# A change to a kernel

A Trainium2 kernel in raw Bass. Each change is traced through the code before it is run; then its result is given, and at the end why.

## The inputs

From the reference program:

~~~python
D_MODEL = 1024
BATCH = 1
SEQ = 2048
DEPTH = 1
DEC_BATCH = 8
DEC_SEQ = 8
PAST_LEN = 16384
PAGE_SIZE = 128
N_META = 16
HEAD_DIM = 64
ATT_HEADS = D_MODEL // HEAD_DIM
KV_HEADS = ATT_HEADS // 4
GQA_GROUP = ATT_HEADS // KV_HEADS
ATT_WIDTH = ATT_HEADS * HEAD_DIM
KV_WIDTH = KV_HEADS * HEAD_DIM
WINDOW = 128
ATT_SCALE = HEAD_DIM ** -0.5
ML_HEADS = 4
ML_WIDTH = D_MODEL
ML_DHEAD = ML_WIDTH // ML_HEADS
CHUNK = 128
ROPE_THETA = 10000.0
RMS_EPS = 1e-6
IN_WIDTHS = (ATT_WIDTH, KV_WIDTH, KV_WIDTH, ATT_WIDTH, ML_WIDTH, ML_WIDTH, ML_WIDTH, ML_WIDTH, ML_WIDTH, ML_HEADS, ML_HEADS, D_MODEL, D_MODEL)
N_IN = sum(IN_WIDTHS)
F_GATE_OFF = sum(IN_WIDTHS[:10])
kernel_name = "hybrid_swa_sink_mlstm_gated_merge_step"
_drawn_inputs = setup_inputs
def setup_inputs(seed: int = 0) -> dict:
    key = jax.random.key(seed)
    ks = jax.random.split(key, 20)
    f32 = jnp.float32
    x_prompt = jax.random.normal(ks[0], (BATCH, SEQ, D_MODEL), f32)
    x_sample = jax.random.normal(ks[1], (DEC_BATCH, DEC_SEQ, D_MODEL), f32)
    cache_win_k = jax.random.normal(ks[2], (DEPTH, DEC_BATCH, WINDOW, KV_HEADS, HEAD_DIM), f32)
    cache_win_v = jax.random.normal(ks[3], (DEPTH, DEC_BATCH, WINDOW, KV_HEADS, HEAD_DIM), f32)
    cache_meta_k = jax.random.normal(ks[4], (DEPTH, DEC_BATCH, N_META, KV_HEADS, HEAD_DIM), f32)
    cache_meta_v = jax.random.normal(ks[5], (DEPTH, DEC_BATCH, N_META, KV_HEADS, HEAD_DIM), f32)
    state_C = 0.05 * jax.random.normal(ks[6], (DEPTH, DEC_BATCH, ML_HEADS, ML_DHEAD, ML_DHEAD), f32)
    state_n = 0.1 * jnp.abs(jax.random.normal(ks[7], (DEPTH, DEC_BATCH, ML_HEADS, ML_DHEAD), f32))
    state_m = jax.random.normal(ks[8], (DEPTH, DEC_BATCH, ML_HEADS), f32)
    meta_tokens = jax.random.normal(ks[9], (N_META, D_MODEL), f32)
    g_pre = 1.0 + 0.05 * jax.random.normal(ks[10], (DEPTH, D_MODEL), f32)
    w_in = jax.random.normal(ks[11], (DEPTH, D_MODEL, N_IN), f32) * (D_MODEL ** -0.5)
    b_in = 0.02 * jax.random.normal(ks[12], (DEPTH, N_IN), f32)
    b_in = b_in.at[:, F_GATE_OFF:F_GATE_OFF + ML_HEADS].add(jnp.linspace(3.0, 6.0, ML_HEADS, dtype=f32))
    sinks = 0.5 * jax.random.normal(ks[13], (DEPTH, ATT_HEADS), f32)
    w_pa = jax.random.normal(ks[14], (DEPTH, ATT_WIDTH, D_MODEL), f32) * (ATT_WIDTH ** -0.5)
    w_pb = jax.random.normal(ks[15], (DEPTH, ML_WIDTH, D_MODEL), f32) * (ML_WIDTH ** -0.5)
    w_out = jax.random.normal(ks[16], (DEPTH, D_MODEL, D_MODEL), f32) * (D_MODEL ** -0.5)
    g_post = 1.0 + 0.05 * jax.random.normal(ks[17], (DEPTH, D_MODEL), f32)
    return {"x_prompt": x_prompt, "x_sample": x_sample,
            "cache_win_k": cache_win_k, "cache_win_v": cache_win_v,
            "cache_meta_k": cache_meta_k, "cache_meta_v": cache_meta_v,
            "state_C": state_C, "state_n": state_n, "state_m": state_m,
            "meta_tokens": meta_tokens, "g_pre": g_pre, "w_in": w_in, "b_in": b_in, "sinks": sinks,
            "w_pa": w_pa, "w_pb": w_pb, "w_out": w_out, "g_post": g_post}
def setup_inputs(seed=0):
    import zlib
    import numpy as np
    out = dict(_drawn_inputs(seed))
    spreads = {}
    factors = {'sinks': 8.0}
    for name, (base, spread) in spreads.items():
        noise = np.random.default_rng([zlib.crc32(name.encode()), seed]).standard_normal(out[name].shape)
        drawn = base * np.exp(spread * noise) if base else spread * noise
        out[name] = __import__('jax').numpy.asarray(drawn.astype(out[name].dtype))
    for name, factor in factors.items():
        out[name] = (out[name] * factor).astype(out[name].dtype)
    return out
~~~

## The kernel

This version passes the check below. Parts that the changes do not touch are left out, as marked.

~~~python
from contextlib import ExitStack
import numpy as np
import concourse.bass as bass
from concourse import mybir
F32 = mybir.dt.float32
F32R = mybir.dt.float32r
ACT = mybir.ActivationFunctionType
ALU = mybir.AluOpType
AX_X = mybir.AxisListType.X
P = 128
D = 1024
KT = D // P
SEQ = 2048
NMETA = 16
NB = 8
DT = 8
S0 = 64
# ... lines 18 to 20 left out
KVH = 4
# ... lines 22 to 25 left out
MH = 4
MD = 256
JD = MD // P
NPT = SEQ // P
NT = NPT + 1
# ... lines 31 to 35 left out
C_VA = C_KA + KVH * HD
C_ZA = C_VA + KVH * HD
# ... lines 38 to 42 left out
C_IF = C_ZM + D
C_GA = C_IF + 2 * MH
# ... lines 45 to 50 stand in the diff
    return [("w_in", c, i * P) for i, c in enumerate(cols)]
def attn_base(n):
# ... lines 53 to 58 left out
def all_chunks():
    chunks, ml, at = [], [], []
# ... lines 61 to 75 left out
    last = np.where(r < NMETA, NMETA - 1, np.where(r < S0, r, S0 + DT * sample_of(r) + DT - 1))
# ... lines 77 to 143 left out
def load_chunk(eng, k, c):
    m, col, _ = k.chunks[c]
# ... lines 146 to 149 left out
    slot = staged(k, c)
    done = k.stage_landed[stage_slot(k, c)]
# ... lines 152 to 157 left out
def run_steps(eng, passes, slot):
    for a in range(passes):
        m0 = NT * a
        head = 3 if a == 0 else 1
        for t in range(head):
            slot(a, t, m0 + t, (m0 + t) % 2, (m0 + t) // 2)
        with eng.Fori(0, (NPT - 1 - head) // 2) as i:
            for t in (head, head + 1):
                m = m0 + t
                slot(a, 2 * i + t, 2 * i + m, m % 2, i + m // 2)
        for t in (NPT - 1, NPT):
            slot(a, t, m0 + t, (m0 + t) % 2, (m0 + t) // 2)
def all_steps(passes, slot):
    for a in range(passes):
        for t in range(NT):
            slot(a, t, NT * a + t, (NT * a + t) % 2, (NT * a + t) // 2)
def is_first(x, bound):
    return isinstance(x, int) and x < bound
def is_last(t):
    return isinstance(t, int) and t == NPT
def prompt_rows(x, t):
    return x[0, (t - 1) * P:t * P] if isinstance(t, int) else x[0, bass.ds((t - 1) * P, P)]
def prelude(nc, k):
    with ExitStack() as ctx:
        def sb(name, shape):
            return ctx.enter_context(nc.sbuf_tensor(name, shape, F32))
        def pb(name):
            return ctx.enter_context(nc.psum_tensor(name, [P, 512], F32))
        def sem(name):
            return k.sem(name)
# ... lines 188 to 226 left out
        p_a = pb("p_a")
        p_b = pb("p_b")
# ... lines 229 to 240 left out
        h_lo = sem("h_lo")
        h_hi = sem("h_hi")
# ... lines 243 to 440 left out
        def _(pe):
# ... lines 442 to 490 left out
            T.matmul(p_b[:, L_M0:L_M0 + MH], seqrow[:, :], smb[:, :], start=True, stop=True).then_inc(g_pe, 1)
# ... lines 492 to 494 left out
            T.transpose(p_a[0:MH * NT, 0:P], k.nm_col[:, :, :], k.ident[:, :]).then_inc(g_pe, 1)
# ... lines 496 to 498 left out
            T.matmul(p_a[:, 384:416], k.ones[:, :], dsel[:, :, :], start=True, stop=True).then_inc(g_pe, 1)
            pe.wait_ge(g_ac, 3)
            T.transpose(p_b[0:MH * NT, 256:256 + P], k.a_col, k.ident[:, :]).then_inc(g_pe, 1)
# ... lines 502 to 507 left out
def act_split_h(nc, k, n, u, landed, projected):
    nc.scalar.wait_ge(k.h_in[u], landed)
    if projected is not None:
        nc.scalar.wait_ge(*projected)
    nc.scalar.activation(k.h_hi[:, u], k.h_raw[:, u], ACT.Copy).then_inc(k.h_hi_ready, 1)
def pool_split_h(nc, k, n, u, projected):
    nc.gpsimd.wait_ge(k.h_hi_ready, n + 1)
    if projected is not None:
# ... lines 516 to 523 stand in the diff
    return last
def mlstm(nc, k):
    A, B, C = 0, 2 * MD, 4 * MD
    with ExitStack() as ctx:
        def sb(name, shape, dt=F32):
            return ctx.enter_context(nc.sbuf_tensor(name, shape, dt))
        def pb(name):
            return ctx.enter_context(nc.psum_tensor(name, [P, 512], F32))
        def sem(name):
            return k.sem(name)
# ... lines 534 to 537 left out
        to = sb("ml_to", [P, MD])
# ... lines 539 to 542 left out
        qkt = sb("ml_qkt", [P, 2 * JD, P])
        qat = sb("ml_qat", [P, JD, P])
        wlog = sb("ml_wlog", [P, P])
        wexp = sb("ml_wexp", [P, P])
        wqk = sb("ml_wqk", [P, P])
        kw = sb("ml_kw", [P, MD])
        cn = sb("ml_cn", [P, 2, JD, MD + 1])
# ... lines 550 to 556 stand in the diff
        nrow = sb("ml_nrow", [NB * MH + MH, MD])
        p_a, p_b, p_c, p_t = pb("ml_pa"), pb("ml_pb"), pb("ml_pc"), pb("ml_pt")
        p_s, p_n, p_u = pb("ml_ps"), pb("ml_pn"), [pb("ml_pu0"), pb("ml_pu1")]
        proj_a, proj_b, proj_c = sem("proj_a"), sem("proj_b"), sem("proj_c")
        qk_ready, vo_ready, z_ready = sem("qk_ready"), sem("vo_ready"), sem("z_ready")
# ... lines 562 to 566 left out
        kw_ready, n_done, u_done, um_done = sem("kw_ready"), sem("n_done"), sem("u_done"), sem("um_done")
        c_ready, den_step, y_ready, y_tr, yt_ready = (sem("c_ready"), sem("den_step"), sem("y_ready"), sem("y_tr"),
                                                      sem("yt_ready"))
# ... lines 570 to 575 stand in the diff
        c_out, n_tr, n_row = sem("c_out"), sem("n_tr"), sem("n_row")
        prep_in, prep_hi, prep_lo, prep_dif = sem("prep_in"), sem("prep_hi"), sem("prep_lo"), sem("prep_dif")
        prep_out = [sem("prep_out0"), sem("prep_out1")]
# ... lines 579 to 584 stand in the diff
            if n < 1 or unit >= N_PASS * KH:
                return ()
            return range(N_PAIR * unit + 2 * part, N_PAIR * unit + (2, 4, 7)[part])
        def split_plan(h, t, part):
            if not isinstance(t, int) or t < NPT - 1:
                return []
            plan = {(NPT - 1, "b"): (0, 1), (NPT - 1, "c"): (2, 3), (NPT - 1, "end"): (4, 5, 6, 7), (NPT, "b"): (8, 9)}
# ... lines 592 to 599 stand in the diff
                              k.b_in[0:1, c + h * MD:c + (h + 1) * MD].to_broadcast([P, MD])).then_inc(bias_in[h % 2], 16)
        @block.sync
        def _(sp):
# ... lines 603 to 620 left out
            def slot(h, t, n, u, half):
                if isinstance(t, int) and t == 0:
                    if h + 1 < MH:
                        if h >= 1:
                            sp.wait_ge(z_ready, NT * h)
# ... lines 626 to 630 left out
                for c in prepared(n - 1):
                    store_prep(c)
                    if c % N_PAIR == N_PAIR - 1 and c + 1 < N_PAIR * N_PASS * KH:
                        load_prep(c // N_PAIR + 1)
                if not is_first(n, 1):
# ... lines 636 to 638 left out
                    sp.dma_start(y_dram(ph, pt), yt[:, 1 - u]).then_inc(y_out[1 - u], 16)
                if not (isinstance(n, int) and n + 2 > last_n):
                    load_rows(n + 2, u)
                if isinstance(n, int) and n == 2:
                    for dst, src in ((k.o_s_wk, k.cache_win_k), (k.o_s_wv, k.cache_win_v)):
                        sp.dma_start(dst[0, :, 0:WIN - DT].rearrange("b w h d -> b (w h d)"),
                                     src[0, :, DT:WIN].rearrange("b w h d -> b (w h d)")).then_inc(shift_out, 16)
# ... lines 646 to 652 stand in the diff
                        sp.dma_start(k.o_s_c[0, b, h].rearrange("(j p) e -> p j e", p=P),
                                     cs[:, b, :, 0:MD]).then_inc(cs_out, 16)
# ... lines 655 to 658 left out
            def y_dram(h, t):
                j = KT + JD * h
                if isinstance(t, int):
                    return k.y_t[t, :, j:j + JD, :]
                return k.y_t[bass.ds(t, 1), :, j:j + JD, :].rearrange("a p j n -> (a p) j n")
            all_steps(MH, slot)
            sp.wait_ge(yt_ready, last_n + 1)
            sp.dma_start(y_dram(MH - 1, NPT), yt[:, last_n % 2]).then_inc(y_out[last_n % 2], 16)
# ... lines 667 to 674 left out
            for s in prep_out:
                sp.wait_ge(s, 16 * N_PAIR * N_PASS * KH // 2)
        @block.scalar
        def _(act):
            for c in (8, 9):
                act_split_chunk(nc, k, c)
            def slot(h, t, n, u, half):
# ... lines 682 to 699 left out
                act.wait_ge(z_ready, n + 1)
# ... lines 701 to 704 left out
                if not is_first(n, 1):
                    act.wait_ge(y_tr, n)
                    if not is_first(n, 3):
                        act.wait_ge(y_out[1 - u], 16 * (half if u else half - 1))
# ... lines 709 to 715 left out
                act_split_h(nc, k, n + 2, u, 16 * (half + 2), (proj_c, n + 1))
                splits(h, t, "end")
            def splits(h, t, part):
                for block_free, count, c in split_plan(h, t, part):
                    act.wait_ge(block_free, count)
                    act_split_chunk(nc, k, c)
            run_steps(act, MH, slot)
            act.wait_ge(y_tr, last_n + 1)
            act.wait_ge(y_out[last_n % 2], 16 * (last_n // 2))
            nc.scalar.activation(yt[:, last_n % 2], p_c[:, MD:2 * MD].rearrange("p (j c) -> p j c", c=P),
# ... lines 726 to 732 stand in the diff
                                   k.state_C[0, b, h].rearrange("(j p) e -> p j e", p=P)).then_inc(cs_in, 16)
# ... lines 734 to 740 stand in the diff
                    prepare(c)
            def prepare(c):
                G = nc.gpsimd
                unit, i = c // N_PAIR, c % N_PAIR
# ... lines 745 to 750 left out
                elif slot == T3:
# ... lines 752 to 768 left out
        def _(dve):
# ... lines 770 to 779 left out
            def evict_b(h, n, u):
# ... lines 781 to 785 left out
                V.tensor_tensor(o[:, u], p_b[:, MD:2 * MD], bias[:, h % 2, B + MD:C], ALU.add).then_inc(vo_ready, 1)
            def evict_c(h, n, u):
                dve.wait_ge(proj_c, n + 1)
                V.tensor_tensor(z[:, u], p_c[:, 0:MD], bias[:, h % 2, C:C + MD], ALU.add).then_inc(z_ready, 1)
# ... lines 790 to 792 left out
            def slot(h, t, n, u, half):
                tile0 = isinstance(t, int) and t == 0
                last = isinstance(t, int) and t == NPT
                more = not (last and h == MH - 1)
                hn = h + 1 if last else h
# ... lines 798 to 803 left out
                if not is_first(n, 1):
                    dve.wait_ge(n_done, n)
                    dve.wait_ge(wexp_ready, n)
                V.tensor_tensor(qat[:, :, :], qkt[:, 0:JD, :], rows[:, u, 1, :].unsqueeze(1).to_broadcast([P, JD, P]),
                                ALU.mult).then_inc(qat_ready, 1)
                V.scalar_tensor_tensor(out=wlog[:, :], in0=rows[:, u, 0, :], scalar=k.g_col[:, h, tc],
                                       in1=k.lmask[:, 0 if tile0 else 1, :], op0=ALU.add,
                                       op1=ALU.min).then_inc(wlog_ready, 1)
# ... lines 812 to 820 stand in the diff
                V.scalar_tensor_tensor(out=zo[:, :], in0=to[:, :], scalar=1.0, in1=z[:, u], op0=ALU.add,
                                       op1=ALU.mult).then_inc(zo_ready, 1)
                dve.wait_ge(s_done, n + 1)
                dve.wait_ge(wexp_ready, n + 1)
                V.scalar_tensor_tensor(out=wqk[:, :], in0=p_s[:, 2 * P:3 * P], scalar=MD ** -0.5, in1=wexp[:, :],
                                       op0=ALU.mult, op1=ALU.mult).then_inc(wqk_ready, 1)
                dve.wait_ge(zo_ready, n + 1)
                V.scalar_tensor_tensor(out=gate[:, :], in0=tz[:, :], scalar=1.0, in1=zo[:, :], op0=ALU.add,
                                       op1=ALU.mult).then_inc(gate_ready, 1)
                splits(h, t, "c")
                if more:
                    evict_c(hn, n + 1, 1 - u)
                if tile0:
                    if h >= 2:
                        dve.wait_ge(c_out, 16 * (h - 1))
                    dve.wait_ge(um_done, h + 1)
# ... lines 837 to 858 stand in the diff
                dve.wait_ge(den_step, 3 * n + 1)
                V.tensor_tensor(den[:, 1:2], p_n[:, MD:MD + 1], den[:, 0:1], ALU.max).then_inc(den_step, 1)
# ... lines 861 to 864 left out
                if not is_first(n, 1):
# ... lines 866 to 872 stand in the diff
                        q = V.scalar_tensor_tensor(out=cn[:, h % 2, j, :], in0=cn[:, h % 2, j, :],
                                                   scalar=k.al_col[:, h, tc], in1=p_u[j][:, 0:MD + 1],
                                                   op0=ALU.mult, op1=ALU.add)
                    q.then_inc(c_ready, 1)
                if last:
# ... lines 878 to 888 stand in the diff
                    dve_split_chunk(nc, k, c)
            run_steps(dve, MH, slot)
# ... lines 891 to 893 left out
        def _(pe):
            T = nc.tensor
# ... lines 896 to 915 stand in the diff
                for j in range(JD):
                    q = T.transpose(p_c[:, MD + j * P:MD + (j + 1) * P], y[:, j * P:(j + 1) * P], k.ident[:, :])
                q.then_inc(y_tr, 1)
            block_a(0, 0, 0, True)
            block_b(0, 0, 0, True)
            block_c(0, 0, 0, True)
            def slot(h, t, n, u, half):
                tile0 = isinstance(t, int) and t == 0
                last = isinstance(t, int) and t == NPT
# ... lines 925 to 931 stand in the diff
                pe.wait_ge(qk_ready, n + 1)
                for j in range(2 * JD):
# ... lines 934 to 940 stand in the diff
                for j in range(JD):
                    q = T.matmul(p_s[:, 2 * P:3 * P], qkt[:, JD + j, :], qkt[:, j, :], start=(j == 0), stop=(j == JD - 1))
                q.then_inc(s_done, 1)
# ... lines 944 to 950 stand in the diff
                    pe.wait_ge(y_ready, n)
                if tile0:
# ... lines 953 to 956 left out
                for j in range(JD):
                    T.matmul(p_n[:, 0:MD + 1], qat[:, j, :], cn[:, h % 2, j, :], start=(j == 0), stop=False)
                T.matmul(p_n[:, 0:MD + 1], wqk[:, :], k.vaug[:, u, :], start=False, stop=True).then_inc(n_done, 1)
                pe.wait_ge(kw_ready, n + 1)
                pe.wait_ge(cs_ready, NB * (h + 1))
# ... lines 962 to 969 stand in the diff
                for j in range(JD):
# ... lines 971 to 1010 stand in the diff
def attention(nc, k):
# ... lines 1012 to 1015 left out
    with ExitStack() as ctx:
        def sb(name, shape, dt=F32):
            return ctx.enter_context(nc.sbuf_tensor("at_" + name, shape, dt))
        def pb(name):
            return ctx.enter_context(nc.psum_tensor("at_bank_" + name, [P, 512], F32))
        def sem(name):
            return k.sem("at_" + name)
# ... lines 1023 to 1073 left out
        p_a, p_b, p_t = pb("pa"), pb("pb"), pb("pt")
# ... lines 1075 to 1077 left out
        proj_a, proj_b = sem("proj_a"), sem("proj_b")
        qkv_ready, z_ready, rab_ready, rot_ready, bias_in = (sem("qkv_ready"), sem("z_ready"), sem("rab_ready"),
# ... lines 1080 to 1082 left out
                                                            sem("exp_ready"), sem("es_ready"))
# ... lines 1084 to 1091 stand in the diff
                                                                sem("vm_ready"), sem("smm_ready"))
        PE_N, DVE_N, ACT_N = 9, 15, 8
        last_m = KVH * NT - 1
# ... lines 1095 to 1100 left out
        def _(sp):
            def load_bias(a):
                for c, width, at in ((C_QA, W, QC), (C_KA, HD, KC), (C_VA, HD, VC), (C_ZA, W, ZC)):
                    src = k.b_in[0:1, c + a * width:c + (a + 1) * width]
                    sp.dma_start(bias[:, a % 2, at:at + width], src.to_broadcast([P, width])).then_inc(bias_in, 16)
# ... lines 1106 to 1125 left out
            def slot(a, t, m, u, half):
                nxt = isinstance(t, int) and t >= NPT - 1
                load_h(sp, k, BASE + m + 2, u, t - (NPT - 1) + (a + 1) // KVH if nxt else t + 2, True)
                if isinstance(t, int) and t == 0 and a + 1 < KVH:
                    sp.wait_ge(z_ready, m + 1)
# ... lines 1131 to 1135 left out
                if not is_first(m, 1):
                    prev = (a - 1, NPT) if isinstance(t, int) and t == 0 else (a, t - 1)
                    sp.wait_ge(yt_ready, m)
                    sp.dma_start(y_dram(*prev), yt[:, 1 - u]).then_inc(y_out[1 - u], 16)
                if isinstance(t, int) and t == 0 and a + 1 == KVH:
                    sp.wait_ge(k.w_lo_ready, len(k.chunks))
                    sp.wait_ge(k.w_hi_ready, len(k.chunks))
                    sp.wait_ge(proj_a, m)
                    sp.wait_ge(proj_b, m)
# ... lines 1145 to 1156 stand in the diff
                        sp.dma_start(om[0, 0, :, a], kvo[0:NMETA, j]).then_inc(kv_out, 16)
                        for b in range(NB):
                            sp.dma_start(osm[0, b, WIN - DT:, a], kvo[S0 + DT * b:S0 + DT * (b + 1), j]).then_inc(kv_out, 16)
                    if a + 1 < KVH:
                        load_chunk(sp, k, k.AT[a] + 5 + STG)
                if isinstance(t, int) and t == NPT:
                    sp.wait_ge(kvo_ready, 4 * a + 4)
                    for j, o in enumerate((k.o_p_wk, k.o_p_wv)):
                        sp.dma_start(o[0, 0, :, a], kvo[:, j]).then_inc(kv_out, 16)
# ... lines 1166 to 1174 stand in the diff
        @block.gpsimd
        def _(pool):
            nc.gpsimd.memset(vs[:, :, :], 0.0).then_inc(setup, 1)
            nc.gpsimd.memset(kt[:, :], 0.0).then_inc(setup, 1)
            nc.gpsimd.memset(smm[:, :, :], 0.0).then_inc(setup, 1)
            pool.wait_ge(setup, 3)
            def keep_v(a, t, m, u):
# ... lines 1182 to 1184 left out
                if isinstance(m, int) and m % NT == 0 and m:
                    pool.wait_ge(kvo_ready, 4 * a)
                v = qkv[:, VC:ZC]
                nc.gpsimd.tensor_tensor(vs[:, key_slot(a, u), :], v, k.ones[:, 0:HD], ALU.mult).then_inc(v_ready, 1)
            keep_v(0, 0, 0, 0)
            def slot(a, t, m, u, half):
                last = isinstance(t, int) and t == NPT
                tile0 = isinstance(t, int) and t == 0
                if not (is_last(t) and a == KVH - 1):
                    pool_split_h(nc, k, BASE + m + 2, u, (proj_a, m + 1))
                if tile0 or last:
                    first = 4 * a + (2 if last else 0)
                    if first:
                        pool.wait_ge(kv_out, 16 * (a * (2 * NB + 4) + (2 * NB + 2 if last else 0)))
# ... lines 1199 to 1206 left out
        def _(act):
            def slot(a, t, m, u, half):
                tile0 = isinstance(t, int) and t == 0
# ... lines 1210 to 1274 left out
        def _(dve):
# ... lines 1276 to 1325 left out
            def slot(a, t, m, u, half):
                tile0 = isinstance(t, int) and t == 0
# ... lines 1328 to 1438 left out
        def _(pe):
# ... lines 1440 to 1446 left out
            def block_b(a, m, u, new):
                if new:
                    pe.wait_ge(k.w_hi_ready, k.AT[a] + 5)
                    pe.wait_ge(k.w_lo_ready, k.AT[a] + 5)
                ready(a, m, u, z_ready)
                project(nc, p_b[:, 0:W], k.h_hi[:, u], k.h_lo[:, u], k, attn_base(a) + ZC, W).then_inc(proj_b, 1)
            def block_a(a, m, u):
                ready(a, m, u, qkv_ready)
                project(nc, p_a[:, 0:ZC], k.h_hi[:, u], k.h_lo[:, u], k, attn_base(a), ZC).then_inc(proj_a, 1)
# ... lines 1456 to 1463 left out
            def slot(a, t, m, u, half):
                tile0 = isinstance(t, int) and t == 0
# ... lines 1466 to 1509 left out
                for g in range(GRP):
                    pe.wait_ge(pt_ready, (GRP + 1) * m + g + 1)
                    o = p_o[:, g * HD:(g + 1) * HD]
                    T.matmul(o, pt[:, g, 0:P], vs[:, 0, :], start=(g == 0), stop=False,
                             skip_group_check=True)
# ... lines 1515 to 1520 left out
            def samples(a, m, u):
# ... lines 1522 to 1549 left out
                for i in range(2):
# ... lines 1551 to 1554 left out
                    T.matmul(o[:, cols], spt[:, i, 2 * P:], vs[:, key_slot(a, m % 2), :], start=False, stop=False,
                             skip_group_check=True)
# ... lines 1557 to 1573 left out
N_PASS = 5
GA, PA, GB, PB, OUT = range(N_PASS)
N_ITEM = 1 + NPT // 2
N_PAIR_ITEMS = N_ITEM - 1
N_SINGLE, N_PAIR = 4, 7
# ... lines 1579 to 1621 left out
def block_slots():
    at, spare = [list(range(N_PAIR))], [N_PAIR, N_PAIR + 1]
    for s in range(1, N_PASS):
        old = at[-1]
        at.append([old[FORMER[b]] if b in FORMER else spare[(B11, T1).index(b)] for b in range(N_PAIR)])
        spare = [old[B11], old[B21]]
    return at
SLOT_AT = block_slots()
# ... lines 1630 to 1632 left out
    if slot in SINGLE_SLOT:
# ... lines 1634 to 1636 left out
    if slot in FORMER:
        return last_use(s - 1, FORMER[slot])
    return last_use(s - 2, (B11, B21)[(B11, T1).index(slot)]) if s > 1 else None
def load_count(s, slot):
    at = SLOT_AT[s][slot]
    return (64 if at == 6 else 32) * sum(SLOT_AT[r].count(at) for r in range(1, s + 1))
def load_begins(s, slot, part):
    if slot in FORMER:
        return first_product(N_ITEM * s) + LOAD_AT[slot][part]
    return first_product(N_ITEM * (s - 1) + 2) + 2 * (slot == T1) + part
def load_block(eng, k, s, slot, part, w_rest, landed):
    at = SLOT_AT[s][slot]
    src, rows = k.w_split[s, slot, :, part], slice(KH * part, KH * (part + 1))
    if at == 6:
        for i in range(2):
            eng.dma_start(k.w_all[:, i, rows, 2 * LW:W_COLS].bitcast(F32),
                          src[:, :, i * (LW // 2):(i + 1) * (LW // 2)]).then_inc(landed, 16)
    elif 2 <= at < 6:
        eng.dma_start(k.w_all[:, at % 2, rows, (at // 2 - 1) * LW:(at // 2) * LW].bitcast(F32), src).then_inc(landed, 16)
    else:
        eng.dma_start((k.w_early[:, at, part] if at < 2 else w_rest[:, at - 7, part]).bitcast(F32), src).then_inc(landed, 16)
def tail(nc, k):
    with ExitStack() as ctx:
        def sb(name, shape, dt=F32):
            return ctx.enter_context(nc.sbuf_tensor("tl_" + name, shape, dt))
        def pb(name):
            return ctx.enter_context(nc.psum_tensor("tl_bank_" + name, [P, 512], F32))
        def sem(name):
            return k.sem("tl_" + name)
# ... lines 1666 to 1736 left out
        def c_free(eng, g, row):
# ... lines 1738 to 1746 left out
            elif h // N_ITEM in STORING:
# ... lines 1748 to 1751 left out
        def _(sp):
            def load_weights(s, slot, part):
                if freed_by(s, slot) is not None:
                    sp.wait_ge(prod, freed_by(s, slot))
# ... lines 1756 to 1761 stand in the diff
                src = (k.h_t[t:t + n], k.y_t[t:t + n, :, 0:KT], k.h_t[t:t + n], k.y_t[t:t + n, :, KT:2 * KT],
                       k.m_t[t:t + n])[s]
                sp.dma_start(raw[g % 2][:, 0:n], src.rearrange("a p j n -> p a j n")).then_inc(raw_in[g % 2], 16)
            def load_bias(col):
                sp.dma_start(bias[:, 0:D], k.b_in[0:1, col:col + D].to_broadcast([P, D])).then_inc(bias_in, 16)
            def load_e(g, row):
# ... lines 1768 to 1770 left out
                elif n > 1:
                    sp.wait_ge(scaled[row], n - 1)
                if s == OUT:
                    if t == 0:
                        sp.dma_start(e[S0:P, 0], k.x_sample.rearrange("b t d -> (b t) d")).then_inc(e_in[0], 16)
                    else:
                        sp.dma_start(e[:, row], k.x_prompt[0, (t - 1) * P:t * P]).then_inc(e_in[row], 16)
                else:
                    wait_stored(sp, g - N_ITEM, row)
                    sp.dma_start(e[:, row], (k.ga_t if s == PA else k.gb_t)[t]).then_inc(e_in[row], 16)
# ... lines 1781 to 1811 left out
            for q in range(Q_ALL + 8):
# ... lines 1813 to 1858 left out
                if g is not None and g > N_ITEM * OUT:
                    load_e(g, 0)
                g = ended(q - 5, 1)
                if g is not None and g // N_ITEM == OUT:
                    store(g, 1)
                g = ended(q - 6, 1)
                if g is not None and g // N_ITEM == PB:
                    store(g, 1)
                g = begun(q - 7)
                if g is not None and g > N_ITEM * OUT and not is_single(g):
                    load_e(g, 1)
# ... lines 1870 to 1875 stand in the diff
            def make_sums(g, which):
                n = sums_before(g)
                if g:
                    pool.wait_ge(raw_in[g % 2], raw_count(g))
                if is_single(g):
                    if which == 0:
                        pool.wait_ge(a_lo, split_count(first_product(g - 1) + P5 + 1))
                        G.tensor_tensor(sums[:, 0], raw_block(g, 0, 0), raw_block(g, 0, 1),
                                        ALU.add).then_inc(sums_ready, 1)
                    return
                before, pair_before = first_product(g - 1), g > 0 and not is_single(g - 1)
                if which == 0:
                    if g:
                        pool.wait_ge(a_lo, split_count(before + (P5 if pair_before else 1) + 1))
                    G.tensor_tensor(sums[:, 0], raw_block(g, 1, 0), raw_block(g, 1, 1),
                                    ALU.add).then_inc(sums_ready, 1)
# ... lines 1892 to 1953 left out
        def _(act):
            A = nc.scalar
# ... lines 1956 to 2051 left out
        def _(dve):
            V = nc.vector
            def split_operand(q):
                g, j = N_ITEM * place(q)[0] + place(q)[1], place(q)[2]
                dve.wait_ge(a_hi, split_count(q + 1))
                hi = a_part(q, 0).bitcast(F32)
# ... lines 2058 to 2066 left out
            def evict_single(g, j):
                s, par = g // N_ITEM, g % 2
                bank = (bank_x if j == 3 else bank_z)[par]
# ... lines 2070 to 2158 left out
        def _(pe):
# ... lines 2160 to 2170 left out
            def product(q):
# ... lines 2172 to 2175 left out
                at = SLOT_AT[s][slot]
# ... lines 2177 to 2182 left out
                if is_single(g):
                    bank, fresh = (bank_z if j < 2 else bank_x)[par], j in (0, 2)
# ... lines 2185 to 2188 left out
                else:
                    bank = {P1: bank_x, P2: bank_x, P5: bank_z, P3: bank_z, P6: bank_y, P7: bank_y, P4: bank_y}[j][par]
# ... lines 2191 to 2205 left out
                for t in range(KH):
                    hi, lo = a_part(q, 0)[:, t, :], a_part(q, 1)[:, t, :]
                    T.matmul(bank_of(bank, at), hi, w_row(at, 0, t), start=fresh and t == 0, stop=False,
                             skip_group_check=True)
                    T.matmul(bank_of(bank, at), hi, w_row(at, 1, t), start=False, stop=False, skip_group_check=True)
                    last = T.matmul(bank_of(bank, at), lo, w_row(at, 0, t), start=False, stop=t == KH - 1,
                                    skip_group_check=True)
# ... lines 2213 to 2219 left out
def hybrid_layer(nc, k):
    with ExitStack() as ctx:
        def sb(name, shape, dt=F32):
            return ctx.enter_context(nc.sbuf_tensor(name, shape, dt))
        def sem(name):
            return ctx.enter_context(nc.semaphore(name))
        k.sem = sem
# ... lines 2227 to 2235 left out
        k.gb_t = nc.dram_tensor("gb_t", [NT, P, D], F32).ap()
# ... lines 2237 to 2242 stand in the diff
        with nc.sbuf_tensor("stage", [P, STG, KT, P], F32) as k.stage, nc.sbuf_tensor("prep_raw", [P, 4, LW], F32) as k.prep_raw:
# ... lines 2244 to 2249 left out
        k.h_hi = k.a_all[:, 0].rearrange("p (u i) j n -> p u (i j) n", u=2)
        k.h_lo = k.a_all[:, 1].rearrange("p (u i) j n -> p u (i j) n", u=2)
# ... lines 2252 to 2264 left out
        def sb(name, shape, dt=F32):
            return ctx.enter_context(nc.sbuf_tensor(name, shape, dt))
# ... lines 2267 to 2272 left out
        k.al_smp = sb("al_smp", [P, NB, MH])
        k.n0_col = sb("n0_col", [P, JD, NB * MH])
        k.vaug = sb("vaug", [P, 2, MD + 1])
# ... lines 2276 to 2287 left out
    k.sem = mixer_sem
    with ExitStack() as ctx:
        def sb(name, shape, dt=F32):
            return ctx.enter_context(nc.sbuf_tensor(name, shape, dt))
# ... lines 2292 to 2294 left out
    k.sem = stage_sem
# ... lines 2296 to 2341 left out
~~~

## The check

Each version is built for the chip and then run in the instruction-level simulator with its race detector on. The run must end, and the outputs must be finite and agree with the reference within bounds. A version can fail by a data race, a semaphore race, a deadlock, NaN or inf, wrong values, a read of memory that it has not written, or a refusal by the build. The simulator fills memory that was never written with NaN and refuses most reads of bytes that still belong to an earlier tile. The race detector takes semaphore waits and drains, with what follows from them, as order. Queue order serves between TensorE's matmuls and transposes, except in the row-tile case below; on another engine it does not order a compute instruction's write after an earlier compute instruction's read, whatever the distance. It also counts as data races, when nothing orders them, two engines on one PSUM bank and 32-partition quadrant, reads included; two matmuls from different row tiles of one tiling mode into one bank and quadrant; and two Pool instructions in which different Q7 cores both read or both write the same 16 partitions, the cores being counted from each operand's start partition. A wait on an engine's compute instruction covers its earlier compute instructions. Most reads of SBUF or PSUM bytes last written under another tensor's name are refused, padding included.

## Change 1, to the kernel above

~~~diff
--- before.py
+++ after.py
@@ -45,6 +45,7 @@
 C_GB = C_GA + D
 N_IN = C_GB + D
 W_COLS = 5 * MD
+QZ_DIAG = JD * NB * DT + 2 * DT
 STG = 4
 def mlstm_chunks(h):
     cols = [c + h * MD + j * P for c in (C_QM, C_KM, C_VM, C_OM, C_ZM) for j in range(MD // P)]
@@ -516,8 +517,10 @@
         nc.gpsimd.wait_ge(*projected)
     nc.gpsimd.tensor_tensor(k.h_lo[:, u], k.h_raw[:, u], k.h_hi[:, u].bitcast(F32),
                             ALU.subtract).then_inc(k.h_lo_ready, 1)
-def project(nc, out, hi, lo, k, col, n):
+def project(nc, out, hi, lo, k, col, n, between=None):
     for j in range(KT):
+        if between is not None:
+            between(j)
         nc.tensor.matmul(out, hi[:, j], k.w_hi[:, j, col:col + n], start=(j == 0), stop=False)
         nc.tensor.matmul(out, hi[:, j], k.w_lo[:, j, col:col + n], start=False, stop=False)
         last = nc.tensor.matmul(out, lo[:, j], k.w_hi[:, j, col:col + n], start=False, stop=(j == KT - 1))
@@ -550,7 +553,7 @@
         den = sb("ml_den", [P, 3])
         y = sb("ml_y", [P, MD])
         yt = sb("ml_yt", [P, 2, JD, P])
-        qz = sb("ml_qz", [P, NB, JD, NB * DT])
+        qz = sb("ml_qz", [P, S0 + NB * QZ_DIAG])
         kwz = sb("ml_kwz", [P, NB, MD])
         cs = sb("ml_cs", [P, NB, JD, MD + 1])
         nout = sb("ml_nout", [P, JD, NB * MH + MH])
@@ -570,6 +573,7 @@
         y_out = [sem("y_out0"), sem("y_out1")]
         bias_in = [sem("bias_in0"), sem("bias_in1")]
         qz_ready, kwz_ready, us_done, cs_ready = sem("qz_ready"), sem("kwz_ready"), sem("us_done"), sem("cs_ready")
+        us_half, cs_half = sem("us_half"), sem("cs_half")
         qz_clear = sem("qz_clear")
         ncol_ready, nout_ready = sem("ncol_ready"), sem("nout_ready")
         cs_in, cs_out, shift_out = sem("cs_in"), sem("cs_out"), sem("shift_out")
@@ -579,6 +583,11 @@
         prep_raw = k.prep_raw
         prep_split = k.w_early[:, 1, 1].rearrange("p (u a) n -> p u a n", u=2)
         last_n = MH * NT - 1
+        own_rows = qz[:, S0:].rearrange("p (b x) -> p b x", x=QZ_DIAG)[:, :, 0:JD * NB * DT].rearrange(
+            "p b (j y) -> p b j y", y=NB * DT)[:, :, :, 0:DT]
+        def qz_rows(b, j):
+            at = S0 + (QZ_DIAG - DT) * b + NB * DT * j
+            return qz[:, at:at + NB * DT] if b or j else qz[:, 0:P]
         block = ctx.enter_context(nc.Block())
         def prepared(n):
             unit, part = (n - 1) // 3, (n - 1) % 3
@@ -592,8 +601,6 @@
             chunks = 10 if h + 1 < MH else 5
             return [((proj_a, proj_b, proj_c)[c // 4], NT * (h + 1), k.ML[h] + 10 + c)
                     for c in plan.get((t, part), ()) if c < chunks]
-        def sample_banks(b):
-            return p_u if b % 2 else [p_a, p_b]
         def load_bias(eng, h):
             for i, c in enumerate((C_QM, C_KM, C_VM, C_OM, C_ZM)):
                 eng.dma_start(bias[:, h % 2, i * MD:(i + 1) * MD],
@@ -646,7 +653,7 @@
                 if isinstance(t, int) and t == NPT - 1 and h + 1 < MH:
                     for c in (8, 9):
                         load_chunk(sp, k, k.ML[h] + 10 + c)
-                if isinstance(t, int) and t == 0:
+                if isinstance(t, int) and t == 1:
                     for b in range(NB):
                         c = NB * h + b
                         sp.wait_ge(cs_ready, c + 1)
@@ -726,7 +733,7 @@
                                  ACT.Copy, scale=0.25).then_inc(yt_ready, 1)
         @block.gpsimd
         def _(pool):
-            nc.gpsimd.memset(qz[:, :, :, :], 0.0).then_inc(qz_clear, 1)
+            nc.gpsimd.memset(qz[:, :], 0.0).then_inc(qz_clear, 1)
             def load_states(h):
                 for b in range(NB):
                     pool.dma_start(cs[:, b, :, 0:MD],
@@ -734,7 +741,8 @@
             load_states(0)
             def slot(h, t, n, u, half):
                 pool_split_h(nc, k, n + 2, u, (proj_c, n + 1))
-                if isinstance(t, int) and t == 0 and h + 1 < MH:
+                if isinstance(t, int) and t == 4 and h + 1 < MH:
+                    pool.wait_ge(nout_ready, 2 * h + 1)
                     pool.wait_ge(cs_out, 16 * NB * (h + 1))
                     load_states(h + 1)
                 for c in prepared(n):
@@ -812,9 +820,10 @@
                 if tile0:
                     dve.wait_ge(qat_ready, n + 1)
                     dve.wait_ge(qz_clear, 1)
-                    for b in range(NB):
-                        q = V.tensor_copy(qz[:, b, :, DT * b:DT * (b + 1)], qat[:, :, S0 + DT * b:S0 + DT * (b + 1)])
-                    q.then_inc(qz_ready, 1)
+                    V.tensor_copy(own_rows, qat[:, :, S0:P].rearrange("p j (b t) -> p b j t", t=DT)).then_inc(qz_ready, 1)
+                    if h:
+                        dve.wait_ge(nout_ready, 2 * (h - 1) + 1)
+                    V.tensor_copy(cs[:, :, :, MD], n0_head(h)).then_inc(ncol_ready, 1)
                 if more:
                     evict_b(hn, n + 1, 1 - u)
                 dve.wait_ge(tanh_ready, n + 1)
@@ -837,22 +846,6 @@
                     for j in range(JD):
                         q = V.tensor_copy(cn[:, h % 2, j, :], p_u[j][:, 0:MD + 1])
                     q.then_inc(c_ready, 1)
-                    for b in range(NB):
-                        c = NB * h + b
-                        if b == 0:
-                            for bb in range(2):
-                                ncol(NB * h + bb)
-                        dve.wait_ge(us_done, c + 1)
-                        for j in range(JD):
-                            q = V.scalar_tensor_tensor(out=cs[:, b, j, :], in0=cs[:, b, j, :],
-                                                       scalar=k.al_smp[:, b, h:h + 1],
-                                                       in1=sample_banks(b)[j][:, 0:MD + 1],
-                                                       op0=ALU.mult, op1=ALU.add)
-                        q.then_inc(cs_ready, 1)
-                        if b + 2 < NB:
-                            ncol(c + 2)
-                        dve.wait_ge(cs_ready, c + 1)
-                        V.tensor_copy(nout[:, :, b * MH + h], cs[:, b, :, MD]).then_inc(nout_ready, 1)
                 dve.wait_ge(n_done, n + 1)
                 V.tensor_scalar(den[:, 0:1], p_n[:, MD:MD + 1], -1.0, k.em_col[:, h, tc], ALU.mult,
                                 ALU.max).then_inc(den_step, 1)
@@ -866,7 +859,18 @@
                     dve.wait_ge(y_tr, n)
                 V.scalar_tensor_tensor(out=y[:, :], in0=p_n[:, 0:MD], scalar=den[:, 2:3], in1=gate[:, :],
                                        op0=ALU.mult, op1=ALU.mult).then_inc(y_ready, 1)
-                if not tile0:
+                if tile0:
+                    for b in range(NB):
+                        c = NB * h + b
+                        for j in range(JD):
+                            dve.wait_ge(us_done if j else us_half, c + 1)
+                            V.scalar_tensor_tensor(out=cs[:, b, j, :], in0=cs[:, b, j, :],
+                                                   scalar=k.al_smp[:, b, h:h + 1], in1=p_u[j][:, 0:MD + 1],
+                                                   op0=ALU.mult, op1=ALU.add).then_inc(cs_ready if j else cs_half, 1)
+                    dve.wait_ge(cs_half, NB * (h + 1))
+                    dve.wait_ge(cs_ready, NB * (h + 1))
+                    V.tensor_copy(nout_head(h), cs[:, :, :, MD]).then_inc(nout_ready, 1)
+                else:
                     dve.wait_ge(u_done, n + 1)
                     dve.wait_ge(c_ready, n)
                     for j in range(JD):
@@ -878,11 +882,10 @@
                     dve.wait_ge(c_ready, n + 1)
                     V.tensor_copy(nout[:, :, NB * MH + h], cn[:, h % 2, :, MD]).then_inc(nout_ready, 1)
                 splits(h, t, "end")
-            def ncol(c):
-                b, h = c % NB, c // NB
-                if h:
-                    dve.wait_ge(nout_ready, (NB + 1) * (h - 1) + b + 1)
-                V.tensor_copy(cs[:, b, :, MD], k.n0_col[:, :, b * MH + h]).then_inc(ncol_ready, 1)
+            def n0_head(h):
+                return k.n0_col[:, :, :].rearrange("p j (b m) -> p b j m", m=MH)[:, :, :, h]
+            def nout_head(h):
+                return nout[:, :, 0:NB * MH].rearrange("p j (b m) -> p b j m", m=MH)[:, :, :, h]
             def splits(h, t, part):
                 for block_free, count, c in split_plan(h, t, part):
                     dve.wait_ge(block_free, count)
@@ -896,20 +899,21 @@
             def weights(h, done):
                 pe.wait_ge(k.w_hi_ready, k.ML[h] + done)
                 pe.wait_ge(k.w_lo_ready, k.ML[h] + done)
-            def proj_ab(h, n, u, bank, col, width, done, free, nchunks):
+            def proj_ab(h, n, u, bank, col, width, done, free, nchunks, between=None):
                 if nchunks is not None:
                     weights(h, nchunks)
                 pe.wait_ge(k.h_hi_ready, n + 1)
                 pe.wait_ge(k.h_lo_ready, n + 1)
                 if not is_first(n, 1):
                     pe.wait_ge(free, n)
-                project(nc, bank[:, 0:width], k.h_hi[:, u], k.h_lo[:, u], k, col, width).then_inc(done, 1)
-            def block_a(h, n, u, new):
-                proj_ab(h, n, u, p_a, A, 2 * MD, proj_a, qk_ready, 4 if new else None)
-            def block_b(h, n, u, new):
-                proj_ab(h, n, u, p_b, B, 2 * MD, proj_b, vo_ready, 8 if new else None)
-            def block_c(h, n, u, new):
-                proj_ab(h, n, u, p_c, C, MD, proj_c, z_ready, 10 if new else None)
+                project(nc, bank[:, 0:width], k.h_hi[:, u], k.h_lo[:, u], k, col, width,
+                        between).then_inc(done, 1)
+            def block_a(h, n, u, new, between=None):
+                proj_ab(h, n, u, p_a, A, 2 * MD, proj_a, qk_ready, 4 if new else None, between)
+            def block_b(h, n, u, new, between=None):
+                proj_ab(h, n, u, p_b, B, 2 * MD, proj_b, vo_ready, 8 if new else None, between)
+            def block_c(h, n, u, new, between=None):
+                proj_ab(h, n, u, p_c, C, MD, proj_c, z_ready, 10 if new else None, between)
             def y_transposed(n):
                 pe.wait_ge(y_ready, n + 1)
                 pe.wait_ge(z_ready, n + 2)
@@ -925,7 +929,9 @@
                 more = not (last and h == MH - 1)
                 hn = h + 1 if last else h
                 if more:
-                    block_a(hn, n + 1, 1 - u, last)
+                    block_a(hn, n + 1, 1 - u, last, (lambda j: state_updates(h, j)) if t == 1 else None)
+                if t == 1:
+                    pe.sem_inc(u_done, 1)
                 if not is_first(n, 1):
                     y_transposed(n - 1)
                     pe.wait_ge(qkt_ready, n)
@@ -934,7 +940,7 @@
                     q = T.transpose(p_t[:, j * P:(j + 1) * P], qk[:, j * P:(j + 1) * P], k.ident[:, :])
                 q.then_inc(qk_tr, 1)
                 if more:
-                    block_b(hn, n + 1, 1 - u, last)
+                    block_b(hn, n + 1, 1 - u, last, (lambda j: sample_rows(h, n, j - 3)) if tile0 else None)
                 pe.wait_ge(qkt_ready, n + 1)
                 if not is_first(n, 1):
                     pe.wait_ge(wqk_ready, n)
@@ -944,7 +950,7 @@
                 if more:
                     if not is_first(n, 1):
                         pe.wait_ge(yt_ready, n)
-                    block_c(hn, n + 1, 1 - u, last)
+                    block_c(hn, n + 1, 1 - u, last, (lambda j: sample_rows(h, n, 5 + j) if j < 3 else None) if tile0 else None)
                 pe.wait_ge(wqk_ready, n + 1)
                 pe.wait_ge(vo_ready, n + 1)
                 if not is_first(n, 1):
@@ -962,8 +968,21 @@
                 for j in range(JD):
                     q = T.matmul(p_u[j][:, 0:MD + 1], kw[:, j * P:(j + 1) * P], k.vaug[:, u, :], start=True, stop=True)
                 q.then_inc(u_done, 1)
+            def sample_rows(h, n, b):
+                if not 0 <= b < NB:
+                    return
+                if b == 0:
+                    pe.wait_ge(qz_ready, h + 1)
+                    pe.wait_ge(ncol_ready, h + 1)
+                    pe.wait_ge(cs_in, 16 * NB * (h + 1))
+                    if h:
+                        pe.wait_ge(y_ready, n)
+                for j in range(JD):
+                    T.matmul(p_n[S0:P, 0:MD + 1] if b or j else p_n[:, 0:MD + 1], qz_rows(b, j), cs[:, b, j, :], start=(b == 0 and j == 0), stop=False,
+                             skip_group_check=True)
             def mixed_tile(h, n, u):
-                T.matmul(p_n[:, 0:MD + 1], wqk[:, :], k.vaug[:, u, :], start=True, stop=False, skip_group_check=True)
+                T.matmul(p_n[:, 0:MD + 1], wqk[:, :], k.vaug[:, u, :], start=False, stop=True,
+                         skip_group_check=True).then_inc(n_done, 1)
                 pe.wait_ge(kw_ready, n + 1)
                 if h >= 1:
                     pe.wait_ge(c_ready, n)
@@ -971,40 +990,25 @@
                     q = T.matmul(p_u[j][:, 0:MD + 1], kw[0:NMETA, j * P:(j + 1) * P], k.vaug[0:NMETA, u, :],
                                  start=True, stop=True)
                 q.then_inc(um_done, 1)
-                pe.wait_ge(qz_ready, h + 1)
-                for b in range(NB):
-                    c = NB * h + b
-                    pe.wait_ge(cs_in, 16 * NB * (h + 1))
-                    pe.wait_ge(ncol_ready, c + 1)
-                    for j in range(JD):
-                        q = T.matmul(p_n[S0:P, 0:MD + 1], qz[:, b, j, :], cs[:, b, j, :], start=False,
-                                     stop=(b == NB - 1 and j == JD - 1), skip_group_check=True)
-                    if b == NB - 1:
-                        q.then_inc(n_done, 1)
-                    pe.wait_ge(kwz_ready, c + 1)
+            def state_updates(h, b):
+                c, n = NB * h + b, NT * h
+                pe.wait_ge(n_done, n + 1)
+                pe.wait_ge(kwz_ready, c + 1)
+                for j in range(JD):
                     if b == 0:
-                        pe.wait_ge(qk_ready, n + 2)
-                        pe.wait_ge(vo_ready, n + 2)
-                    elif b == 1:
                         pe.wait_ge(c_ready, n + 1)
                     else:
-                        pe.wait_ge(cs_ready, c - 1)
-                    for j in range(JD):
-                        q = T.matmul(sample_banks(b)[j][:, 0:MD + 1], kwz[S0:P, b, j * P:(j + 1) * P], k.vaug[S0:P, u, :],
-                                     start=True, stop=True)
-                        if j == JD - 1:
-                            q.then_inc(us_done, 1)
-                pe.wait_ge(us_done, NB * (h + 1))
-                pe.wait_ge(cs_ready, NB * (h + 1) - 1)
-                pe.sem_inc(u_done, 1)
-            run_steps(pe, MH, slot)
+                        pe.wait_ge(cs_ready if j else cs_half, c)
+                    T.matmul(p_u[j][:, 0:MD + 1], kwz[S0:P, b, j * P:(j + 1) * P], k.vaug[S0:P, n % 2, :],
+                             start=True, stop=True).then_inc(us_done if j else us_half, 1)
+            all_steps(MH, slot)
             pe.wait_ge(y_ready, last_n + 1)
             pe.wait_ge(yt_ready, last_n)
             for j in range(JD):
                 q = T.transpose(p_c[:, MD + j * P:MD + (j + 1) * P], y[:, j * P:(j + 1) * P], k.ident[:, :])
             q.then_inc(y_tr, 1)
             pe.wait_ge(qkt_ready, last_n + 1)
-            pe.wait_ge(nout_ready, (NB + 1) * MH)
+            pe.wait_ge(nout_ready, 2 * MH)
             for j in range(JD):
                 q = T.transpose(p_t[0:NB * MH + MH, j * P:(j + 1) * P], nout[:, j, :], k.ident[:, :])
             q.then_inc(n_tr, 1)
@@ -1084,8 +1088,8 @@
         den_step, p_tr, pt_ready, o_done = sem("den_step"), sem("p_tr"), sem("pt_ready"), sem("o_done")
         zt_ready, gate_ready, y_ready, y_tr, yt_ready = (sem("zt_ready"), sem("gate_ready"), sem("y_ready"), sem("y_tr"),
                                                         sem("yt_ready"))
-        y_out = [sem("y_out0"), sem("y_out1")]
-        omask_ready, kvo_ready, kv_out, setup = sem("omask_ready"), sem("kvo_ready"), sem("kv_out"), sem("setup")
+        y_out, kv_out = k.at_y_out, k.at_kv_out
+        omask_ready, kvo_ready, setup = sem("omask_ready"), sem("kvo_ready"), sem("setup")
         smp_pe, smp_dve, smp_act = sem("smp_pe"), sem("smp_dve"), sem("smp_act")
         waited, early_in = sem("waited"), sem("early_in")
         sink_done, sink_ready, rep_done, vm_ready, smm_ready = (sem("sink_done"), sem("sink_ready"), sem("rep_done"),
@@ -1145,12 +1149,6 @@
                     for slot in range(4):
                         for part in range(2):
                             load_block(sp, k, 0, slot, part, None, early_in)
-                if is_last(t) and a + 1 == KVH:
-                    sp.wait_ge(proj_a, m + 1)
-                    sp.wait_ge(proj_b, m + 1)
-                    for slot in range(4, N_PAIR):
-                        for part in range(2):
-                            load_block(sp, k, 0, slot, part, None, k.late_in)
                 if isinstance(t, int) and t == 0:
                     sp.wait_ge(kvo_ready, 4 * a + 2)
                     for j, (om, osm) in enumerate(((k.o_p_mk, k.o_s_wk), (k.o_p_mv, k.o_s_wv))):
@@ -1166,9 +1164,11 @@
             run_steps(sp, KVH, slot)
             sp.wait_ge(yt_ready, last_m + 1)
             sp.dma_start(y_dram(KVH - 1, NPT), yt[:, last_m % 2]).then_inc(y_out[last_m % 2], 16)
-            for s in y_out:
-                sp.wait_ge(s, 16 * (last_m + 1) // 2)
-            sp.wait_ge(kv_out, 16 * KVH * (2 * NB + 4))
+            sp.wait_ge(proj_a, last_m + 1)
+            sp.wait_ge(proj_b, last_m + 1)
+            for slot in range(4, N_PAIR):
+                for part in range(2):
+                    load_block(sp, k, 0, slot, part, None, k.late_in)
             sp.wait_ge(early_in, 32 * 4)
             sp.wait_ge(k.h_lo_ready, (MH + KVH) * NT + 1)
             sp.wait_ge(k.h_in[1], 16 * ((MH + KVH) * NT // 2 + 1))
@@ -1756,6 +1756,9 @@
                 load_block(sp, k, s, slot, part, w_rest, w_in[SLOT_AT[s][slot]])
             def load_raw(g):
                 s, t, n = g // N_ITEM, tile_rows(g)[0], len(tile_rows(g))
+                if g == N_ITEM * PA:
+                    for y_out in k.at_y_out:
+                        sp.wait_ge(y_out, 16 * KVH * NT // 2)
                 if s == OUT:
                     sp.wait_ge(mt_out[0], 16 * (row_order(g, n - 1) + 1))
                     sp.wait_ge(mt_out[1], 16 * (row_order(g, n - 1) + 1))
@@ -1870,6 +1873,7 @@
             wait_stored(sp, G_ALL - 1, 0)
             wait_stored(sp, G_ALL - 2, 1)
             sp.wait_ge(single_out, 16 * 3)
+            sp.wait_ge(k.at_kv_out, 16 * KVH * (2 * NB + 4))
         @block.gpsimd
         def _(pool):
             G = nc.gpsimd
@@ -2237,6 +2241,7 @@
         k.pa_t = nc.dram_tensor("pa_t", [NT, P, D], F32).ap()
         k.m_t = nc.dram_tensor("m_t", [NT, P, KT, P], F32).ap()
         k.late_in = sem("late_in")
+        k.at_y_out, k.at_kv_out = [sem("at_y_out0"), sem("at_y_out1")], sem("at_kv_out")
         k.w_split = nc.dram_tensor("w_split", [N_PASS, N_PAIR, P, 2, KH, LW], F32).ap()
         k.weights = (k.w_in[:, C_GA:C_GA + D], k.w_pa, k.w_in[:, C_GB:C_GB + D], k.w_pb, k.w_out)
         k.ident = sb("ident", [P, P])
~~~

### Trace

1. The diff in order.
   - `QZ_DIAG` = 2·8·8 + 16 = 144. `project` gains `between`.
   - `qz` becomes `[P, 64 + 8*144]` = 1216 columns, up from 1024 (+768 bytes). New semaphores `us_half`, `cs_half`; new views `own_rows`, `qz_rows`; `sample_banks` goes.
   - SP stores `cs` at t == 1. Pool loads the next head's states at t == 4 behind `nout_ready`.
   - DVE fills `qz` with one copy and column MD of `cs` with one copy. State updates move behind y of tile 0 and read only `p_u`. For the samples, `nout` gets one copy per head.
   - PE: `sample_rows` inside block_b/block_c of tile 0, `state_updates` inside block_a of t == 1, `u_done` by `sem_inc` there; `all_steps`.
   - Attention: `y_out` and `kv_out` become `k.at_*`. Their end waits go; the tail waits for y_out at `N_ITEM * PA` and for kv_out at its end. The `late_in` loads move behind the last y store.

2. `qz` addressing. A sample's rows are written at 64 + 144b + 64j + 0..7. `qz_rows` starts at 64 + 136b + 64j with width 64, so sample b lands at offset 8b, as required. For j = 1, the j = 0 rows of the same sample sit at 8b − 64, which for b = 7 is −8..−1, just outside. Neighbour b − 1 lies at 8b − 80 or lower; b + 1 lies at 80 or higher. The last window ends at 64 + 952 + 128 = 1144, below 1216. For b = j = 0, `qz[:, 0:P]` adds 64 zero columns from the memset, and DVE waits `qz_clear`. The copy has three free dims [8, 2, 8] on both sides, and `cs[:, :, :, MD]` and `n0_head` are both [P, 8, 2]. These are legal.

3. `p_n`. The first sample matmul has `start=True` on all 128 rows and 257 columns. The others add on rows 64–127, and `wqk` adds with `start=False` and raises `n_done`. All contract over 128 rows, so no row tile differs. Is tile n−1's `p_n` still being read? For h ≥ 1, `pe.wait_ge(y_ready, n)` precedes the first write. Block_b gives j−3 = 0..4 and block_c gives 5, 6, 7: all eight samples once. The interleaved projections are in `p_b` and `p_c`, other banks.

4. Could tile 0 and tile 1 wait on each other? For h = 0, PE slot 0 needs `qz_ready` and `ncol_ready` 1, which DVE raises before `evict_b`, the first thing there that needs block_b to finish. DVE then completes y and waits `us_half` 1. PE reaches block_a of slot 1; the updates wait `n_done` 1, `kwz_ready` and `c_ready` 1, all of slot 0 work. The kwz producer is left out. For b = 1 PE waits `cs_half` 1 and `cs_ready` 1; for b = 7 it waits 7 and 7, while DVE waits 8 and 8 for the last pair. For h = 1, c runs 8 to 15 the same way. No cycle appears in the printed lines. PE now runs `all_steps`, so t == 1 is an integer in every head; under `run_steps` heads 1–3 would have had it inside the loop.

5. `p_u`, `vaug`, `cs`. The `um` matmuls use rows 0–15 and the updates rows 64–127, but `c_ready` n+1 separates them. Tile 1's `p_u` writes follow `cs_ready` NB(h+1). `k.vaug[S0:P, n % 2]` is rewritten for tile 2 only after DVE has passed `us_done` for b = 7, since `evict_b` runs on DVE. DVE reads `cs` after PE waited `cs_in`, a chain through `us_half`. SP waits `cs_ready` c+1 before each store, Pool waits `cs_out` before reload, and `nout_ready` 2h+1 is that head's first `nout` copy. Column MD is disjoint from the loaded 0:MD.

6. `pe.sem_inc(u_done, 1)` is a sequencer increment, and the Trainium skill's PSUM page warns that such an increment can fire while a matmul is in flight. Can it overtake the former tile's `u_done`? The update for b = 7 waited `cs_half` and `cs_ready` NB·h+7, which DVE raised only after PE's update for b = 6 completed, so every matmul before that update is done. Tile 1's increment is issued later. The count stays n+1 per tile, and DVE's wait for tile 1 needs both.

7. Attention's end. The removed lines are `for s in y_out: sp.wait_ge(s, 16 * (last_m + 1) // 2)` and `sp.wait_ge(kv_out, 16 * KVH * (2 * NB + 4))`. The DRAM side: 68 tiles give 34 stores per y_out, and 16·4·17/… is 16·34 = 544 = `16 * KVH * NT // 2`. The wait stands before the first raw load that reads `y_t[..., 0:KT]`. The final kv_out count is unchanged.

8. What of the SBUF side? The last stores read `yt[:, 0]` (tile 66), `yt[:, last_m % 2]` (tile 67) and, at a = 3, t = NPT, `kvo[:, j]`. Pool's highest kv_out wait is 16·(3·20 + 18), which covers all but the last two stores. After issue SP waits `yt_ready`, `proj_a`, `proj_b`, `early_in`, `h_lo_ready` and `h_in[1]`; none is a completion of these stores. The DMA page of the Trainium skill states that completion is not FIFO per issuing engine and that the completion semaphore is the order a kernel has. So at the end of attention these reads of SBUF may be open.

9. Who writes those bytes next? Attention's `sb` allocates inside `with ExitStack() as ctx`, which closes on return, and `tail` opens its own stack, so freed space is handed on. Tail then writes `bias`, `e`, `raw` and `w_rest`. `load_bias` and early `load_weights` of the two spare blocks (`freed_by` None for s = 1) need no product. Nothing printed waits kv_out before the very end, and y_out is waited only at PA's first raw load. The lines that place `yt`, `kvo` and the tail's tensors are left out, so the address match is not proven. A tail tensor over either one could be an unordered write against a DMA read.

10. Remaining: semaphores kept at the outer level avoid late increments to a recycled one. The `late_in` loads still follow `proj_a` and `proj_b` at last_m + 1. The +768 bytes of `qz` cannot be summed.

11. The mixer part closes everywhere it can be followed; its riskiest access, `p_u` reuse, is closed by `cs_half` and `cs_ready`. The open item is the SBUF of the last attention stores, whose own completion waits moved past the point where the tail may reuse the space. The forecast is a data race there, with uncertainty left by the unseen placement.

Verdict before the run: it fails with a data race (chance of passing: 45 in 100).

### Result

The version passed the check. It also gave the right result on a Trainium2 chip.

## Why change 1 passed

A near version read memory that it had not written, or went out of bounds:

~~~text
RuntimeError: Attempt to read data for psum tensor ml_pn (id: 12) accessed memory that's potentially conflicting with
  - p_b (line 186, 
~~~

From that version to this one:

~~~diff
--- before.py
+++ after.py
@@ -554,5 +554,5 @@
         y = sb("ml_y", [P, MD])
         yt = sb("ml_yt", [P, 2, JD, P])
-        qz = sb("ml_qz", [P, NB * QZ_DIAG])
+        qz = sb("ml_qz", [P, S0 + NB * QZ_DIAG])
         kwz = sb("ml_kwz", [P, NB, MD])
         cs = sb("ml_cs", [P, NB, JD, MD + 1])
@@ -584,9 +584,9 @@
         prep_split = k.w_early[:, 1, 1].rearrange("p (u a) n -> p u a n", u=2)
         last_n = MH * NT - 1
-        own_rows = qz[:, :].rearrange("p (b x) -> p b x", x=QZ_DIAG)[:, :, 0:JD * NB * DT].rearrange(
+        own_rows = qz[:, S0:].rearrange("p (b x) -> p b x", x=QZ_DIAG)[:, :, 0:JD * NB * DT].rearrange(
             "p b (j y) -> p b j y", y=NB * DT)[:, :, :, 0:DT]
         def qz_rows(b, j):
-            at = (QZ_DIAG - DT) * b + NB * DT * j
-            return qz[:, at:at + NB * DT]
+            at = S0 + (QZ_DIAG - DT) * b + NB * DT * j
+            return qz[:, at:at + NB * DT] if b or j else qz[:, 0:P]
         block = ctx.enter_context(nc.Block())
         def prepared(n):
@@ -979,5 +979,5 @@
                         pe.wait_ge(y_ready, n)
                 for j in range(JD):
-                    T.matmul(p_n[S0:P, 0:MD + 1], qz_rows(b, j), cs[:, b, j, :], start=(b == 0 and j == 0), stop=False,
+                    T.matmul(p_n[S0:P, 0:MD + 1] if b or j else p_n[:, 0:MD + 1], qz_rows(b, j), cs[:, b, j, :], start=(b == 0 and j == 0), stop=False,
                              skip_group_check=True)
             def mixed_tile(h, n, u):
~~~

The tightest place is the mixed tile's accumulation in `ml_pn`. `mixed_tile` now adds `wqk` over all 128 rows with `start=False`, while 15 of the 16 sample matmuls write only `p_n[S0:P, ...]`. Rows 0–63 therefore need an opening write. It is the first matmul: `p_n[:, 0:MD + 1]` with `qz[:, 0:P]` and `start=True`. Columns 0–63 of `qz` come only from the memset, so rows 0–63 receive zeros, and columns 64–127 are sample 0's window for j = 0.

The near version opened the group on `p_n[S0:P, ...]` alone. The Trainium skill's PSUM page gives the deciding rule: the clear covers only the quadrants written, here the upper two, and a matmul without it adds wherever bits are set. Rows 0–63 then held what went before. The message reports a read of `ml_pn` conflicting with `p_b`, a prelude tensor; it names no instruction, but in the printed lines the accumulating `wqk` matmul of head 0 is the first access to rows 0–63 of `p_n`. The checker refused foreign bytes. The near version on a chip is not run; by the page it could add stale sums there.

`pe.wait_ge(y_ready, n)` keeps the new zeroing behind the previous head's reads of `p_n`.

The trace in hindsight. Steps 9 and 11 misled; step 8's account of the missing waits holds. Step 9 says "freed space is handed on" and step 11 forecasts a race, though step 9 itself records that "the address match is not proven". Missing completion waits on `yt` and `kvo` make a race only if a tail tensor is written over those bytes too soon, and no printed line gives those addresses. The simulator found no such race, and the chip run gave the right result; the lines that place these tensors are not printed. Step 9 also called the spare blocks' loads early without using the printed `load_begins`, which returns `first_product(N_ITEM * (s - 1) + 2)` or more for them; the lines that use it are left out.

Step 3 quoted the full-height opening and step 2 the 64 zero columns of `qz[:, 0:P]` from the memset, both rightly, but neither said why rows 0–63 need that write before the `start=False` add. The zero-region rule would have supplied the reason. Step 7's "16·4·17/…" is incomplete: 16·4·17 // 2 = 544.

To carry over. When a full-height matmul stops opening a PSUM group and becomes a later `start=False` add, check that the new opening matmul covers every quadrant it adds to. A moved completion wait shows a race on reused SBUF only once it is shown that the addresses overlap and that nothing else orders the write behind the read.
